# A change to a kernel

A Trainium2 kernel in Tile for eight cores. Each change is traced through the code before it is run; then its result is given, and at the end why.

## The inputs

From the reference program:

~~~python
D_MODEL = 1024
BATCH = 1
SEQ = 256
DEPTH = 2
CTX_LEN = 256
GRID_W = 64
N_HEADS = 8
HEAD_DIM = 64
ATT_W = N_HEADS * HEAD_DIM
WIN_ROWS = 8
WIN_COLS = 16
HY_W = 512
HY_ORDER = 2
HY_SHORT = 3
HY_EMB = 33
HY_BANDS = (HY_EMB - 1) // 2
HY_FILT = 64
HY_DECAY_TARGET = 1e-2
HY_FAST_PCT = 0.3
HY_SLOW_PCT = 1.5
HY_MAX_DECAY = math.log(HY_DECAY_TARGET) / HY_FAST_PCT
HY_MIN_DECAY = math.log(HY_DECAY_TARGET) / HY_SLOW_PCT
HY_DECAY_SHIFT = 0.05
PROJ_W = 3 * ATT_W + 3 * HY_W + 2 * D_MODEL
D_FF = 2816
N_EXPERTS = 8
TOP_K = 2
N_DENSE = (DEPTH + 1) // 2
N_MOE = DEPTH // 2
N_MOD = 6
EPS = 1e-6
kernel_name = "hybrid_na_hyena_moe_dit_block"
~~~

The reference program's inputs, by name, type and shape, before any split over the cores:

~~~text
x: bfloat16 [1, 256, 1024]
c: bfloat16 [1, 1024]
ctx: bfloat16 [1, 256, 1024]
c_ctx: bfloat16 [1024]
w_mod: bfloat16 [2, 1024, 6144]
b_mod: bfloat16 [2, 6144]
norm1_g: bfloat16 [2, 1024]
norm2_g: bfloat16 [2, 1024]
w_in: bfloat16 [2, 1024, 5120]
rpb: bfloat16 [2, 8, 15, 31]
hy_conv_w: bfloat16 [2, 3, 1536]
hy_conv_b: bfloat16 [2, 1536]
hy_w1: bfloat16 [2, 33, 64]
hy_b1: bfloat16 [2, 64]
hy_w2: bfloat16 [2, 64, 64]
hy_b2: bfloat16 [2, 64]
hy_w3: bfloat16 [2, 64, 1024]
hy_freq: bfloat16 [2, 2, 64]
hy_bias: bfloat16 [2, 2, 512]
w_pa: bfloat16 [2, 512, 1024]
w_pb: bfloat16 [2, 512, 1024]
w_o: bfloat16 [2, 1024, 1024]
ffn_w1: bfloat16 [1, 1024, 2816]
ffn_w3: bfloat16 [1, 1024, 2816]
ffn_w2: bfloat16 [1, 2816, 1024]
moe_router: bfloat16 [1, 1024, 8]
moe_w1: bfloat16 [1, 8, 1024, 2816]
moe_w3: bfloat16 [1, 8, 1024, 2816]
moe_w2: bfloat16 [1, 8, 2816, 1024]
final_g: bfloat16 [1024]
~~~

## The kernel

This version passes the check below. Parts that the changes do not touch are left out, as marked.

~~~python
import math
import numpy as np
import ml_dtypes
from contextlib import ExitStack
from concourse import mybir
import concourse.bass as bass
BF = mybir.dt.bfloat16
F32 = mybir.dt.float32
F16 = mybir.dt.float16
F32R = mybir.dt.float32r
ACT = mybir.ActivationFunctionType
ALU = mybir.AluOpType
AX = mybir.AxisListType
G8 = [list(range(8))]
EPS = 1e-6
C8 = ("core_a", "core_b", "hbm")
NEG = -1e30
FSET = {"fw1", "fw3", "fw2", "ysl", "ysc", "ogc", "mgc", "PTc", "cvb2c", "zxc",
        "ht1c", "ht2c", "hYc", "hzc", "oc", "m1c", "m2c", "mc", "ft1l", "fs1l", "ft3l", "ft1c", "fs1c", "ft3c",
        "ffgl", "ffgc", "prc0", "prc1"}
def input_shard_spec():
    return {
# ... lines 23 to 37 left out
def _bf(a):
    return np.ascontiguousarray(np.asarray(a, np.float32).astype(ml_dtypes.bfloat16))
def _h(a):
    return np.ascontiguousarray(np.asarray(a, np.float32).astype(np.float16))
def _f(a):
    return np.ascontiguousarray(np.asarray(a, np.float32))
def _tables():
    t = np.arange(256)[:, None].astype(np.float64)
# ... lines 46 to 58 left out
    rates = np.abs(np.linspace(hmin, hmax, 1024, dtype=np.float32))
    win = np.exp(-dist[:, None] * rates[None, :]) + 0.05
    win = win.reshape(2, 128, 2, 8, 64).transpose(3, 1, 0, 2, 4).reshape(8, 128, 256)
    col = np.arange(64)
    c0 = np.clip(col - 8, 0, 48)
# ... lines 64 to 67 left out
    tri = (np.arange(128)[:, None] <= np.arange(128)[None, :]).astype(np.float32)
    oh = np.repeat(np.eye(8)[:, None, :], 128, 1)
    blk = np.concatenate([ident, tri, mask], 1)
    return dict(blk=_bf(blk), blh=_h(np.concatenate([ident, cF], 1)), cI=_h(cI), cZ=_f(z.T), cW=_bf(win), oh=_f(oh))
def kernel(tc, ins, outs):
    with ExitStack() as es:
        _body(tc, ins, outs, es)
def _body(tc, ins, outs, es):
    nc = tc.nc
    V, S, P, T = nc.vector, nc.scalar, nc.gpsimd, nc.tensor
    dma = nc.sync.dma_start
    tb = _tables()
    dr = {k: nc.inline_tensor(v, name="tab_" + k) for k, v in tb.items()}
    pid = nc.sync.partition_id()
    pm = es.enter_context(tc.sbuf_pool(name="main", bufs=1))
    ps = es.enter_context(tc.psum_pool(name="ps", bufs=1))
    dpool = es.enter_context(tc.tile_pool(name="dr", bufs=1, space=bass.MemoryType.DRAM))
    pools = {}
    def mt(shape, dt=BF, name="t", tag=None, pool=None):
        tag = tag or name
        pool = pool or pools.get("F" if tag in FSET else None, pm)
        return pool.tile(shape, dt, name=name, tag=tag)
    def pt(name="mm", shape=(128, 512), dt=F32, bufs=5):
        return ps.tile(list(shape), dt, name=name, tag=name, bufs=bufs)
    def ptr(shape, dt=BF):
        return ps.tile(list(shape), dt, name="tr", tag="tr", bufs=3)
    epool_cm = tc.sbuf_pool(name="early", bufs=1)
    ep = epool_cm.__enter__()
    def et(shape, dt=BF, name="t"):
        return ep.tile(shape, dt, name=name, tag=name)
    adma = nc.scalar.dma_start
    PI = math.pi
    craw = et([128, 2], BF, "craw")
    dma(out=craw[:, 0:1], in_=ins["c"].rearrange("o p -> p o"))
    dma(out=craw[:, 1:2], in_=ins["c_ctx"].rearrange("(p o) -> p o", o=1))
    wmf = ins["w_mod"]
    wm0 = et([128, 2048], BF, "wm0")
    dma(out=wm0[:], in_=wmf[0, :, 0:2048])
    xt = et([128, 4, 1024], BF, "xt")
    def load_x(s):
        dma(out=xt[:, 2 * s:2 * s + 2, :], in_=ins[("x", "ctx")[s]][0].rearrange("(t p) d -> p t d", p=128))
# ... lines 109 to 116 left out
    cF = blh[:, 128:896].rearrange("p (t f) -> p t f", t=2)
    rows = et([128, 128], BF, "rows")
    warm = et([128, 2], F32, "warm")
    V.memset(warm[:], 0.0)
    adma(out=blk[:], in_=dr["blk"][:, :])
    S.activation(warm[:], warm[:], ACT.Silu)
    cs = mt([128, 2], F16, "cs")
    csi = S.activation(cs[:], craw[:], ACT.Silu)
    after_cs = ExitStack()
    after_cs.enter_context(tc.issue_after(csi.ins))
    adma(out=rows[0:96, :], in_=ins["b_mod"].rearrange("l (j p) -> (l j) p", p=128))
    adma(out=rows[96:112, :], in_=ins["norm1_g"].rearrange("l (j p) -> (l j) p", p=128))
    adma(out=rows[112:128, :], in_=ins["norm2_g"].rearrange("l (j p) -> (l j) p", p=128))
    adma(out=blh[:, 0:128], in_=dr["blh"][:, 0:128])
    rp = et([30, 128], BF, "rp")
    V.memset(rp[:], 0.0)
    adma(out=rp[:, 48:79], in_=ins["rpb"].rearrange("l h r c -> (l h r) c"))
    after_cs.close()
    cZ = et([33, 256], F32, "cZ")
    dma(out=cZ[:], in_=dr["cZ"][:, :])
    hfrow = et([4, 128], BF, "hfrow")
    dma(out=hfrow[0:1, :], in_=ins["hy_b1"].rearrange("l f -> (l f)").rearrange("(o f) -> o f", o=1))
    dma(out=hfrow[1:2, :], in_=ins["hy_b2"].rearrange("l f -> (l f)").rearrange("(o f) -> o f", o=1))
    dma(out=hfrow[2:4, :].rearrange("o (l f) -> o l f", l=2), in_=ins["hy_freq"].rearrange("l o f -> o l f"))
    hw1b = et([33, 2, 64], BF, "hw1b")
    dma(out=hw1b[:], in_=ins["hy_w1"].rearrange("l k f -> k l f"))
    hw2b = et([128, 128], BF, "hw2b")
    V.memset(hw2b[:], 0.0)
    for l in range(2):
        dma(out=hw2b[l * 64:l * 64 + 64, l * 64:l * 64 + 64], in_=ins["hy_w2"][l])
    win = [et([128, 8, 640], BF, "win0"), mt([128, 8, 640], BF, "win1")]
    PIECES = [(0, 1536, 64), (64, 0, 64), (128, 2048, 64), (192, 512, 64), (256, 2560, 64), (320, 1024, 64),
              (384, 3072, 128), (512, 4096, 128)]
    def load_win(l):
        wv = ins["w_in"][l].rearrange("(k p) f -> p k f", p=128)
        for d0, s0, w in PIECES:
            dma(out=win[l][:, :, d0:d0 + w], in_=wv[:, :, bass.ds(pid * w + s0, w)])
    load_win(0)
    hw3b = et([128, 2, 64], BF, "hw3b")
    for l in range(2):
        dma(out=hw3b[l * 64:l * 64 + 64], in_=ins["hy_w3"][l].rearrange("k (o c) -> k o c", o=2)[:, :, bass.ds(pid * 64, 64)])
    cW = et([128, 2, 128], BF, "cW")
    dma(out=cW[:], in_=dr["cW"][bass.ds(pid, 1), :, :].rearrange("o p (t f) -> p (o t) f", t=2))
    hrow = et([24, 64], BF, "hrow")
    dma(out=hrow[0:18, :], in_=ins["hy_conv_w"].rearrange("l j (s c) -> (l j s) c", s=3)[:, bass.ds(pid * 64, 64)])
    dma(out=hrow[18:24, :], in_=ins["hy_conv_b"].rearrange("l (s c) -> (l s) c", s=3)[:, bass.ds(pid * 64, 64)])
    hbr = et([1, 4, 64], BF, "hbr")
    dma(out=hbr[:], in_=ins["hy_bias"].rearrange("l o c -> (l o) c").rearrange("(u a) c -> u a c", u=1)[:, :, bass.ds(pid * 64, 64)])
    cbt = mt([128, 6, 64], BF, "cbt")
    dma(out=cbt[:], in_=ins["hy_conv_b"].rearrange("l (s c) -> (l s) c", s=3).rearrange("(u a) c -> u a c", u=1)
        [:, :, bass.ds(pid * 64, 64)].to_broadcast([128, 6, 64]))
    dma(out=blh[:, 128:896], in_=dr["blh"][:, 128:896])
    rpd = dpool.tile([30, 64, 128], BF, name="rpd")
    dma(out=rpd[:, :, :], in_=rp[:].unsqueeze(1).to_broadcast([30, 64, 128]))
    cI = mt([96, 4, 256], F16, "cI")
    dma(out=cI[:], in_=dr["cI"][:, :].rearrange("p (q f) -> p q f", q=4))
    oh = mt([128, 8], F32, "oh")
    dma(out=oh[:], in_=dr["oh"][bass.ds(pid, 1), :, :].rearrange("o p e -> p (o e)"))
    xo = et([128, 4, 128], BF, "xo")
    for s, nm in enumerate(("x", "ctx")):
        dma(out=xo[:, 2 * s:2 * s + 2, :],
            in_=ins[nm][0].rearrange("(t p) d -> p t d", p=128)[:, :, bass.ds(pid * 128, 128)])
    bm = mt([128, 2, 2, 256], BF, "bm")
    def load_bm(l):
        for r in range(4):
            base = rpd[:, :, :]
            src = bass.AP(base.tensor, base.offset + (l * 15 + 7 - r) * 8192 + 63, [[127, 64], [8192, 4], [1, 64]])
            p0 = (r % 2) * 64
            dma(out=bm[p0:p0 + 64, l, r // 2, :].rearrange("p (i k) -> p i k", i=4), in_=src)
    mw1 = mt([128, 8, 2816], BF, "mw1")
    for i in range(1, 6):
        dma(out=mw1[:, i, 0:2048], in_=wmf[i // 3, :, (i % 3) * 2048:(i % 3 + 1) * 2048])
    load_bm(0)
    wpab = [None, None]
    wo = [None, None]
    def load_merge(l):
        wpab[l] = mt([128, 8, 128], BF, "wpab")
        wo[l] = mt([128, 8, 128], BF, "wo")
        dma(out=wpab[l][0:64], in_=ins["w_pb"][l].rearrange("(r c) f -> c r f", c=64))
        dma(out=wpab[l][64:128], in_=ins["w_pa"][l].rearrange("(r c) f -> c r f", c=64))
        dma(out=wo[l][:], in_=ins["w_o"][l].rearrange("(k p) f -> p k f", p=128))
    FT = [(0, 128), (128, 128), (256, 96)]
    wq, wdone = [], []
    info = mybir.DependencyInfo(mybir.DependencyClass.Sync, mybir.DependencyReason.DATA)
    def wflush(n, gate):
        for i in range(min(n, len(wq))):
            d, src = wq.pop(0)
            ins_ = dma(out=d, in_=src)
            if len(wdone) > 1:
                tc.add_manual_dep(ins_.ins, wdone[-2].ins.name, info, reason="weight queue")
            if i < 2 and gate is not None:
                tc.add_manual_dep(ins_.ins, gate.ins.name, info, reason="weight gate")
            wdone.append(ins_)
    def allgather(dst, src, pat="R p f -> S p R f", stream=None):
        with tc.collective(replica_groups=G8, shared_outs=[dst], sems=1, stream=stream) as cc:
            (recv,) = cc.sems
            inc = cc.remote_dma_broadcast_einops(dst, src, remote_sem=recv, repeat=pat)
            return cc.wait_inc(recv, inc, acquire=[dst])
    def alltoall(dst, src, pat="R p S f -> S p R f", stream=None):
        with tc.collective(replica_groups=G8, shared_outs=[dst], sems=1, stream=stream) as cc:
            (recv,) = cc.sems
            inc = cc.remote_dma_broadcast_einops(dst, src, remote_sem=recv, rearrange=pat)
            cc.wait_inc(recv, inc, acquire=[dst])
    def tt(e, out, a, b, op):
        return e.tensor_tensor(out=out, in0=a, in1=b, op=op)
    def ts(e, out, a, s1, op0, s2=None, op1=None):
        if op1 is None:
            return e.tensor_scalar(out=out, in0=a, scalar1=s1, scalar2=None, op0=op0)
        return e.tensor_scalar(out=out, in0=a, scalar1=s1, scalar2=s2, op0=op0, op1=op1)
    def stt(out, a, sc, b, op0, op1):
        return V.scalar_tensor_tensor(out=out, in0=a, scalar=sc, in1=b, op0=op0, op1=op1)
    mhalf = mt([128, 1], F32, "mhalf")
    V.memset(mhalf[:], -0.5)
    def rpow(out, a):
        return P.tensor_tensor(out=out, in0=a, in1=mhalf[:].to_broadcast(list(a.shape)), op=ALU.pow)
    M, A, SUB = ALU.mult, ALU.add, ALU.subtract
    def act(out, in_, f, **kw):
        return S.activation(out, in_, f, **kw)
    onesq = mt([128, 128], BF, "onesq")
    V.memset(onesq[:], 1.0)
# ... lines 237 to 239 left out
    E = mybir.EngineType
# ... lines 241 to 243 left out
    for j in range(16):
        T.matmul(mp[:, 2 * j:2 * j + 2], lhsT=wm0[:, j * 128:(j + 1) * 128], rhs=cs[:], start=True, stop=True)
    ms0 = et([128, 32], F32, "ms0")
    V.tensor_copy(ms0[:], mp[:, 0:32])
    mg0 = et([128, 8, 32], F32, "mg0")
    allgather(mg0[:], ms0[:])
    V.tensor_copy(identf[:], ident)
    h1 = et([128, 8, 512], F16, "h1")
    ss = mt([128, 4], F32, "ss")
    xn = et([128, 4, 1024], F16, "xn")
    scr = win[1][:].rearrange("p k f -> p (k f)")
    rs = mt([128, 4], F32, "rs")
    def norm_rs(s):
        q0, q1 = 2 * s, 2 * s + 1
        act(scr[:, s * 2048:s * 2048 + 1024], xt[:, q0, :], ACT.Square, accum_out=ss[:, q0:q0 + 1])
        V.scalar_tensor_tensor(out=scr[:, s * 2048 + 1024:s * 2048 + 2048], in0=xt[:, q1, :], scalar=1.0, in1=xt[:, q1, :],
                               op0=M, op1=M, accum_out=ss[:, q1:q1 + 1])
        c2 = slice(2 * s, 2 * s + 2)
        ts(V, rs[:, c2], ss[:, c2], 1.0 / 1024, M, EPS, A)
        rpow(rs[:, c2], rs[:, c2])
    def norm_xn(s):
        for q in (2 * s, 2 * s + 1):
            ts(V, xn[:, q, :], xt[:, q, :], rs[:, q:q + 1], M)
    norm_rs(0)
    trp = ptr([128, 128])
    T.transpose(trp[:], rows[:], ident)
    bT = mt([128, 128], F32, "bT")
    V.tensor_copy(bT[:], trp[:])
    norm_rs(1)
    norm_xn(0)
    Mod = mt([128, 2, 48, 2], F32, "Mod")
    red0 = et([128, 32], F32, "red0")
    V.tensor_reduce(out=red0[:], in_=mg0[:].rearrange("p r c -> p c r"), axis=AX.X, op=A)
    tt(V, Mod[:, 0, 0:16, :], red0[:].rearrange("p (j s) -> p j s", s=2),
       bT[:, 0:16].unsqueeze(2).to_broadcast([128, 16, 2]), A)
    g1T = [bT[:, 96 + 8 * l:104 + 8 * l] for l in range(2)]
    A10 = mt([128, 8, 2], F32, "A10")
    stt(A10[:], Mod[:, 0, 8:16, :], 1.0, g1T[0].unsqueeze(2).to_broadcast([128, 8, 2]), A, M)
    def h1_tile(s, k):
        tp = ptr([128, 256], F16)
        for q in range(2):
            T.transpose(tp[:, q * 128:(q + 1) * 128], xn[:, 2 * s + q, k * 128:(k + 1) * 128], identh)
        o = h1[:, k, s * 256:(s + 1) * 256]
        if k % 2 == 0:
            ts(V, o, tp[:], A10[:, k, s:s + 1], M, Mod[:, 0, k, s:s + 1], A)
        else:
            act(o, tp[:], ACT.Identity, scale=A10[:, k, s:s + 1], bias=Mod[:, 0, k, s:s + 1])
    hfp = ptr([128, 4])
    T.transpose(hfp[:], hfrow[:], ident[0:4, 0:4])
# ... lines 293 to 295 left out
    tt(V, fb[:], hf[:, 0:2], hf[:, 2:4], M)
    hw1 = et([33, 128], F32, "hw1")
    P.tensor_copy(hw1[:], hw1b[:].rearrange("k l f -> k (l f)"))
    hw2 = et([128, 128], F32, "hw2")
    P.tensor_copy(hw2[:], hw2b[:])
    def sine(dst, psrc, o):
        arg = et([128, 256], F32, "sarg")
        ts(V, arg[:], psrc, hf[:, 2 + o:3 + o], M, fb[:, o:o + 1], A)
        kk = et([128, 256], F32, "skk")
        ts(V, kk[:], arg[:], 1.0 / (2 * PI), M, 12582912.0, A)
        ts(V, kk[:], kk[:], 12582912.0, SUB, -2 * PI, M)
        tt(V, arg[:], arg[:], kk[:], A)
        ts(V, arg[:], arg[:], 3.1415925, ALU.min, -3.1415925, ALU.max)
        act(dst, arg[:], ACT.Sin)
    fa1 = et([128, 256], F32, "fa1")
    fa2 = et([128, 256], F32, "fa2")
    fp1 = pt()
    T.matmul(fp1[:, 0:256], lhsT=hw1[:], rhs=cZ[:], start=True, stop=True)
# ... lines 314 to 318 left out
    def conv_consts():
        hp = ptr([64, 24])
        T.transpose(hp[:], hrow[:], ident[0:24, 0:24])
        V.tensor_copy(hc[:], hp[:])
        hv = hc[:, 0:18].rearrange("p (j s) -> p j s", s=3)[:, :, 2]
        ts(V, hv, hv, 1.0 / 64, M)
        hv = hc[:, 18:24].rearrange("p (j s) -> p j s", s=3)[:, :, 2]
        ts(V, hv, hv, 1.0 / 64, M)
        for l in range(2):
            tt(P, dgc[:, 9 * l:9 * l + 9, :], identh[0:64, 0:64].unsqueeze(1).to_broadcast([64, 9, 64]),
               hc[:, 9 * l:9 * l + 9].unsqueeze(2).to_broadcast([64, 9, 64]), M)
    dgc = mt([64, 18, 64], F16, "dgc")
    HA = mt([96, 2, 2, 4, 64], F16, "HA")
    HB = mt([96, 2, 2, 4, 64], F16, "HB")
    hw3 = et([128, 128], F32, "hw3")
    P.tensor_copy(hw3[:], hw3b[:].rearrange("k o c -> k (o c)"))
    hw = et([128, 2, 2, 128], F16, "fhw")
    def filters(l):
        if True:
            p3 = pt()
            for q in range(2):
                T.matmul(p3[:, q * 128:(q + 1) * 128], lhsT=fa2[l * 64:l * 64 + 64, q * 128:(q + 1) * 128],
                         rhs=hw3[l * 64:l * 64 + 64, :], start=True, stop=True)
            tt(V, hw[:, l].rearrange("p t f -> p (t f)"), p3[:, 0:256], cW[:].rearrange("p t f -> p (t f)"), M)
            tt(V, hw[0:1, l, 1, :], hw[0:1, l, 1, :], hbr[:, 2 * l:2 * l + 2, :].rearrange("u o c -> u (o c)"), A)
        if True:
            p4 = pt()
            for q in range(4):
                for t2 in range(2):
                    T.matmul(p4[0:96, q * 128:(q + 1) * 128], lhsT=cF[:, t2, q * 96:(q + 1) * 96], rhs=hw[:, l, t2, :],
                             start=(t2 == 0), stop=(t2 == 1))
            pv = p4[0:96, :].rearrange("p (q o c) -> p o q c", q=4, o=2)
            for d in range(2):
                act(HA[:, l, :, 2 * d:2 * d + 2, :], pv[:, :, 0:2, :], ACT.Copy, scale=1.0 / 16)
            act(HB[:, l, :, 2:4, :], pv[:, :, 2:4, :], ACT.Copy, scale=1.0 / 16)
            act(HB[:, l, :, 0:2, :], pv[:, :, 2:4, :], ACT.Copy, scale=-1.0 / 16)
    def mask_bias(l):
        for qt in range(2):
            tt(V, bm[:, l, qt, :].rearrange("p (i k) -> p i k", i=4),
               bm[:, l, qt, :].rearrange("p (i k) -> p i k", i=4),
               cmask.unsqueeze(1).to_broadcast([128, 4, 64]), ALU.min)
    xres = [mt([128, 256], F32, "xr0"), mt([128, 256], F32, "xr1")]
    def own_x():
        for s in range(2):
            tp = ptr([128, 256])
            for q in range(2):
                T.transpose(tp[:, q * 128:(q + 1) * 128], xo[:, 2 * s + q, :], ident)
            act(xres[s][:], tp[:], ACT.Copy)
    mw3a = mt([128, 4, 2816], BF, "mw3a")
    mg1 = mw3a[:, 0, 0:2560].bitcast(F32)
    ms1 = mw3a[:, 1, 0:320].bitcast(F32)
    tmpo = mw3a[:, 1, 512:896].bitcast(F32)
    ownM = mt([128, 2, 6, 2], F32, "ownM")
    ownG = mt([128, 4], F32, "ownG")
    oA = mt([128, 3, 2], F32, "oA")
    hg = mt([128, 2, 2], F32, "hg")
    sh20 = mt([128, 8, 2], F16, "sh20")
    sh11 = mt([128, 8, 2], F16, "sh11")
    sh2 = mt([128, 8], F32, "sh2")
    def mods_rest():
        mp2 = pt()
        for i in range(1, 6):
            for j in range(16):
                n = (i - 1) * 16 + j
                T.matmul(mp2[:, 2 * n:2 * n + 2], lhsT=mw1[:, i, j * 128:(j + 1) * 128], rhs=cs[:], start=True, stop=True)
        V.tensor_copy(ms1, mp2[:, 0:160])
        mv = mg1.rearrange("p (r c) -> p r c", r=8)
        allgather(mv, ms1)
        for h in (4, 2, 1):
            tt(P, mv[:, 0:h, :], mv[:, 0:h, :], mv[:, h:2 * h, :], A)
        tt(P, Mod[:].rearrange("p l j s -> p (l j) s")[:, 16:96, :], mv[:, 0, :].rearrange("p (j s) -> p j s", s=2),
           bT[:, 16:96].unsqueeze(2).to_broadcast([128, 80, 2]), A)
        P.tensor_copy(sh20[:], Mod[:, 0, 24:32, :])
        P.tensor_copy(sh11[:], Mod[:, 1, 0:8, :])
        P.tensor_copy(sh2[:], Mod[:, 1, 24:32, 0])
        def pick(out, prod, n):
            for h in (4, 2):
                tt(P, prod[:, :, 0:h], prod[:, :, 0:h], prod[:, :, h:2 * h], A)
            tt(P, out, prod[:, :, 0], prod[:, :, 1], A)
        tv = tmpo.rearrange("p (a e) -> p a e", e=8)
        tt(P, tv.rearrange("p (a s) e -> p a s e", s=2),
           Mod[:].rearrange("p l (m k) s -> p (l m) s k", k=8),
           oh[:].unsqueeze(1).unsqueeze(1).to_broadcast([128, 12, 2, 8]), M)
        pick(ownM[:].rearrange("p l m s -> p (l m s)"), tv, 24)
        tg = tv[:, 0:4, :]
        tt(P, tg, bT[:, 96:128].rearrange("p (a e) -> p a e", e=8), oh[:].unsqueeze(1).to_broadcast([128, 4, 8]), M)
        pick(ownG[:], tg, 4)
        for l in range(2):
            ts(P, hg[:, l, :], ownM[:, l, 2, :], 16.0, M)
        for i, (l, m, gi) in enumerate(((0, 4, 2), (1, 1, 1), (1, 4, 3))):
            ts(P, oA[:, i, :], ownM[:, l, m, :], 1.0, A, ownG[:, gi:gi + 1], M)
    def scale_q(l):
        ts(P, win[l][:, :, 64:128], win[l][:, :, 64:128], 0.125, M)
    def cw(l, j, s):
        i = (l * 3 + j) * 3 + s
        return hc[:, i:i + 1]
    def cb(l, s):
        return hc[:, 18 + 3 * l + s:19 + 3 * l + s]
    NAMES = ("l", "c")
    U = [[mt([128, 258], F16, f"u{m}{n}") for m in range(3)] for n in NAMES]
    for us in U:
        for ut in us:
            P.memset(ut[0:64, 0:1], 0.0)
            P.memset(ut[0:64, 257:258], 0.0)
    def proj_u(l, s, m, rhs, rstd=None, bias=None, full=True):
        lo = 0 if full else 64
        sl = slice(lo, 128)
        pp = pt()
        for k in range(8):
            mm = T.matmul(pp[sl, 0:256], lhsT=win[l][:, k, m * 128 + lo:(m + 1) * 128], rhs=rhs(k),
                          start=(k == 0), stop=(k == 7))
        ut = U[s][m][:, 1:257]
        if rstd is None:
            act(ut[sl, :], pp[sl, 0:256], ACT.Copy)
        else:
            rv = rstd()
            tmp = mt([128, 256], F16, f"utmp{NAMES[s]}", tag=f"utmp{m % 2}")
            tt(V, tmp[sl, :], pp[sl, 0:256], rv[sl, :], M)
            act(ut[sl, :], tmp[sl, :], ACT.Identity, bias=bias[sl, m, s:s + 1])
        return mm
    G = [[mt([128, 256], F16, f"g{m}{n}") for m in (3, 4)] for n in NAMES]
    def proj_g(l, s, m, rhs, rstd=None, bias=None):
        pp = pt()
        for k in range(8):
            T.matmul(pp[:, 0:256], lhsT=win[l][:, k, m * 128:(m + 1) * 128], rhs=rhs(k),
                     start=(k == 0), stop=(k == 7))
        gt = G[s][m - 3]
        if rstd is None:
            act(gt[:], pp[:, 0:256], ACT.Tanh, scale=0.5)
        else:
            tmp = mt([128, 256], F32, f"gtmp{NAMES[s]}")
            tt(V, tmp[:], pp[:, 0:256], rstd()[:], M)
            act(gt[:], tmp[:], ACT.Tanh, scale=0.5, bias=bias[:, m, s:s + 1])
        ts(V, gt[:], gt[:], 1.0, A, (1.0 / 32, 2.0)[m - 3], M)
    def UV(s):
        return [U[s][m][:, 1:257] for m in range(3)]
    def vtok(u2, s):
        n = NAMES[s]
        tp = ptr([128, 2, 64], F16)
        for q in range(2):
            T.transpose(tp[:, q, :], u2[64:128, q * 128:(q + 1) * 128], identh[64:128, 64:128])
        vt = mt([128, 2, 64], F16, f"vt{n}")
        act(vt[:], tp[:], ACT.Copy)
        return vt
    def attention(l, s, u, kv, o):
        n = NAMES[s]
        nk = len(kv)
        w = 256 * nk
        PT = mt([128, 2 * nk, 256], F16, f"PT{n}")
        sps, prs = [], []
        for qt in range(2):
            sp = pt()
            qs = u[0][64:128, qt * 128:(qt + 1) * 128]
            for b in range(nk):
                loc = (s == 0 and b == 0)
                T.matmul(sp[:, b * 256:(b + 1) * 256], lhsT=qs, rhs=kv[b][0][64:128, :], start=True, stop=not loc)
                if loc:
                    T.matmul(sp[:, 0:256], lhsT=ident, rhs=bm[:, l, qt, :], start=False, stop=True)
            nmx = mt([128, 1], F32, f"nmx{n}{qt}")
            V.tensor_reduce(out=nmx[:], in_=sp[:, 0:w], axis=AX.X, op=ALU.max, negate=True)
            den = mt([128, 1], F32, f"den{n}{qt}")
            pr = mt([128, 512], F16, f"pr{n}{qt}")
            act(pr[:, 0:w], sp[:, 0:w], ACT.Exp, bias=nmx[:], accum_out=den[:])
            prs.append((pr, den))
        yield
        for qt in range(2):
            pr, den = prs[qt]
            rd = mt([128, 1], F32, f"rd{n}{qt}")
            V.reciprocal(rd[:], den[:])
            ts(V, pr[:, 0:w], pr[:, 0:w], rd[:], M)
        yield
        for qt in range(2):
            pr, den = prs[qt]
            tp = ptr([128, 2 * nk, 128], F16)
            for kt in range(2 * nk):
                T.transpose(tp[:, kt, :], pr[:, kt * 128:(kt + 1) * 128], identh)
            act(PT[:, :, qt * 128:(qt + 1) * 128], tp[:], ACT.Copy)
        yield
        op = pt()
        for kt in range(2 * nk):
            T.matmul(op[64:128, 0:256], lhsT=kv[kt // 2][1][:, kt % 2, :], rhs=PT[:, kt, :],
                     start=(kt == 0), stop=(kt == 2 * nk - 1))
        act(o[64:128, :], op[64:128, 0:256], ACT.Copy)
    def hyena(l, s, o):
        n = NAMES[s]
        u0, u1, u2 = U[s]
        tap = lambda j, i: dgc[:, (l * 3 + j) * 3 + i, :]
        cp = pt()
        for i, ui in ((0, u0), (1, u1)):
            for q in range(2):
                for j in range(3):
                    T.matmul(cp[:, (2 * i + q) * 64:(2 * i + q + 1) * 64], lhsT=ui[0:64, q * 128 + j:q * 128 + j + 128],
                             rhs=tap(j, i), start=(j == 0), stop=(j == 2))
        zx = mt([128, 2, 2, 64], F16, f"zx{n}")
        for i in range(2):
            tt(V, zx[:, i], cp[:, i * 128:(i + 1) * 128].rearrange("p (q c) -> p q c", q=2),
               cbt[:, 3 * l + i, :].unsqueeze(1).to_broadcast([128, 2, 64]), A)
        c2 = pt()
        for j in range(3):
            T.matmul(c2[0:64, 0:256], lhsT=tap(j, 2), rhs=u2[0:64, j:j + 256], start=(j == 0), stop=(j == 2))
        x2 = mt([64, 256], F16, f"cvb2{n}")
        act(x2[:], c2[0:64, 0:256], ACT.Identity, bias=cb(l, 2))
        yield
        zt = zx[:, 0]
        for od in range(2):
            up = pt()
            for q in range(6):
                qq = q % 4
                for t2 in range(2):
                    T.matmul(up[0:96, q * 64:(q + 1) * 64], lhsT=cF[:, t2, qq * 96:(qq + 1) * 96], rhs=zt[:, t2, :],
                             start=(t2 == 0), stop=(t2 == 1))
            t1 = mt([96, 256], F16, f"ht1{n}")
            t2_ = mt([96, 256], F16, f"ht2{n}")
            Y = mt([96, 4, 64], F16, f"hY{n}")
            tt(V, t1[:], up[0:96, 0:256], HA[:, l, od].rearrange("p q c -> p (q c)"), M)
            tt(V, t2_[:], up[0:96, 128:384], HB[:, l, od].rearrange("p q c -> p (q c)"), M)
            tt(V, Y[:].rearrange("p q c -> p (q c)"), t1[:], t2_[:], A)
            yield
            yp = pt()
            if od == 0:
                for t2 in range(2):
                    for q in range(4):
                        T.matmul(yp[:, t2 * 64:(t2 + 1) * 64], lhsT=cI[:, q, t2 * 128:(t2 + 1) * 128], rhs=Y[:, q, :],
                                 start=(q == 0), stop=(q == 3))
                z2 = mt([128, 2, 64], F16, f"hz{n}")
                tt(V, z2[:], yp[:, 0:128].rearrange("p (q c) -> p q c", q=2), zx[:, 1], M)
                zt = z2
                yield
            else:
                for q in range(4):
                    T.matmul(yp[0:64, 0:256], lhsT=Y[:, q, :], rhs=cI[:, q, :], start=(q == 0), stop=(q == 3))
                tt(V, o[0:64, :], yp[0:64, 0:256], x2[:], M)
    def drive(*gens):
        gens = list(gens)
        while gens:
            for g in list(gens):
                try:
                    next(g)
                except StopIteration:
                    gens.remove(g)
    def merge(l, s, o, gate):
        n = NAMES[s]
        g = G[s]
        og = mt([128, 8, 256], F16, f"og{n}")
        allgather(og[:], o[:], stream=n)
        yield
        pb, pa = pt(), pt()
# ... lines 566 to 574 left out
        mg = mt([128, 8, 256], F16, f"mg{n}")
        allgather(mg[:], m[:], stream=n)
        yield
        pw = pt()
# ... lines 579 to 581 left out
    XS = [None, None]
    def send_x(s, scale):
# ... lines 584 to 586 left out
        act(sq[:], xres[s][:], ACT.Square)
        ts(V, xa[:, 0:256], xres[s][:], scale, M)
        sp = pt()
        for q in range(2):
            T.matmul(sp[:, q:q + 1], lhsT=sq[:, q * 128:(q + 1) * 128], rhs=onesq[:, 0:1], start=True, stop=True)
        V.tensor_copy(xa[:, 256:258], sp[:, 0:2])
        xg = mt([128, 8, 258], BF, f"xg{n}")
        allgather(xg[:], xa[:], stream=n)
        memo = []
        def rstd():
            if memo:
                return memo[0]
            r2 = mt([128, 2], F32, f"r2{n}")
            V.tensor_reduce(out=r2[:], in_=xg[:, :, 256:258].rearrange("p r c -> p c r"), axis=AX.X, op=A)
            ts(V, r2[:], r2[:], 1.0 / 1024, M, EPS, A)
            rpow(r2[:], r2[:])
            dgr = mt([128, 2, 128], F32R, f"dgr{n}", tag="dgr")
            for q in range(2):
                ts(V, dgr[:, q, :], identf[:], r2[:, q:q + 1], M)
            rb = pt()
            T.matmul(rb[:, 0:256], lhsT=onesr[:], rhs=dgr[:].rearrange("p q t -> p (q t)"), start=True, stop=True)
            rv = mt([128, 256], F32, f"rstd{n}")
            act(rv[:], rb[:, 0:256], ACT.Copy)
            memo.append(rv)
            return rv
        XS[s] = (xg[:, :, 0:256], rstd)
    def ffn0(s, bias):
        n = NAMES[s]
        xg, rstd = XS[s]
        gt = mt([128, 3, 256], BF, f"ffg{n}")
        for i, (o, w) in enumerate(FT):
            p1, p3 = pt(), pt()
            for k in range(8):
                mm = T.matmul(p1[0:w, 0:256], lhsT=fw1[:, k, o:o + w], rhs=xg[:, k, :], start=(k == 0), stop=(k == 7))
            for k in range(8):
                T.matmul(p3[0:w, 0:256], lhsT=fw3[:, k, o:o + w], rhs=xg[:, k, :], start=(k == 0), stop=(k == 7))
            if s == 0 and i == 0:
                wflush(12, mm)
            rv = rstd()
            t1 = mt([128, 256], F32, f"ft1{n}")
            s1 = mt([128, 256], F32, f"fs1{n}")
            t3 = mt([128, 256], F32, f"ft3{n}")
            tt(V, t1[0:w, :], p1[0:w, 0:256], rv[0:w, :], M)
            act(s1[0:w, :], t1[0:w, :], ACT.Silu, bias=bias[0:w, i, s:s + 1])
            tt(V, t3[0:w, :], p3[0:w, 0:256], rv[0:w, :], M)
            stt(gt[0:w, i, :], t3[0:w, :], bias[0:w, 3 + i, s:s + 1], s1[0:w, :], A, M)
            yield
        ys = mt([128, 8, 256], BF, f"ys{n}")
        for d2 in range(4):
            pp = pt()
            for h in range(2):
                dk = 2 * d2 + h
                for i, (o, w) in enumerate(FT):
                    T.matmul(pp[:, h * 256:(h + 1) * 256], lhsT=fw2[0:w, i, dk * 128:(dk + 1) * 128],
                             rhs=gt[0:w, i, :], start=(i == 0), stop=(i == 2))
            dst = ys[:, 2 * d2:2 * d2 + 2, :].rearrange("p a b -> p (a b)")
            if d2 % 2 == 0:
                act(dst, pp[:], ACT.Copy)
            else:
                V.tensor_copy(dst, pp[:])
        yr = mt([128, 8, 256], BF, f"og{n}")
        alltoall(yr[:], ys[:], stream=n)
        yield
        pp = pt()
        for r in range(8):
            T.matmul(pp[:, 0:256], lhsT=ident, rhs=yr[:, r, :], start=(r == 0), stop=(r == 7))
        stt(xres[s][:], pp[:, 0:256], own(0, 5, s), xres[s][:], M, A)
    def tail0(s, o, bias):
        yield from merge(0, s, o, hg[:, 0, s:s + 1])
        send_x(s, oA[:, 0, s:s + 1])
        yield
        yield from ffn0(s, bias())
        send_x(s, oA[:, 1, s:s + 1])
    def own(l, m, s):
        return ownM[:, l, m, s:s + 1]
    def bias_cols(w, cols, shift, name):
        bp = pt()
        for i, (wt, o, wd) in enumerate(cols):
            for k in range(8):
                T.matmul(bp[0:wd, 2 * i:2 * i + 2], lhsT=wt[:, k, o:o + wd], rhs=shift[:, k, :],
                         start=(k == 0), stop=(k == 7))
        b = mt([128, len(cols), 2], F32, name)
        nn = len(cols)
        V.memset(b[:], 0.0)
        for i, (wt, o, wd) in enumerate(cols):
            V.tensor_copy(b[0:wd, i, :], bp[0:wd, 2 * i:2 * i + 2])
        return b
    def run(g, n=1):
        for _ in range(n):
            next(g, None)
    scale_q(0)
    hs = lambda s: (lambda k: h1[:, k, s * 256:(s + 1) * 256])
    ol = mt([128, 256], F16, "ol")
# ... lines 680 to 691 left out
    proj_u(0, 1, 1, hs(1))
    filters(0)
    proj_u(0, 1, 2, hs(1))
    vc = vtok(UV(1)[2], 1)
    vl = vtok(UV(0)[2], 0)
    mask_bias(0)
    run(hyl)
    atl = attention(0, 0, UV(0), [(UV(0)[1], vl), (UV(1)[1], vc)], ol)
    run(atl)
    proj_u(0, 1, 0, hs(1))
    run(hyl)
    proj_g(0, 0, 3, hs(0))
    run(atl)
    run(hyl)
    proj_g(0, 0, 4, hs(0))
    run(atl)
    run(hyl)
    run(atl)
    bfs = []
    tl, tcx = tail0(0, ol, lambda: bfs[0]), tail0(1, oc, lambda: bfs[0])
    run(tl)
    proj_g(0, 1, 3, hs(1))
    proj_g(0, 1, 4, hs(1))
    mods_rest()
    filters(1)
    own_x()
    load_merge(0)
    load_win(1)
    load_bm(1)
    rt = mt([128, 8], BF, "rt")
    dma(out=rt[:], in_=ins["moe_router"][0])
    epool_cm.__exit__(None, None, None)
    fpool_cm = tc.sbuf_pool(name="fpool", bufs=1, reuse_waits="tile")
    pools["F"] = fpool_cm.__enter__()
    fw1 = mt([128, 8, 352], BF, "fw1")
    fw3 = mt([128, 8, 352], BF, "fw3")
    fw2 = mt([128, 3, 1024], BF, "fw2")
    dma(out=fw1[:], in_=ins["ffn_w1"][0].rearrange("(k p) f -> p k f", p=128))
    dma(out=fw3[:], in_=ins["ffn_w3"][0].rearrange("(k p) f -> p k f", p=128))
    for i, (o, n) in enumerate(FT):
        dma(out=fw2[0:n, i, :], in_=ins["ffn_w2"][0, o:o + n, :])
    w1v = ins["moe_w1"][0, 0].rearrange("(k p) f -> p k f", p=128)
    w3v = ins["moe_w3"][0, 0].rearrange("(k p) f -> p k f", p=128)
    HF = 1408
    for k in range(8):
        for h in range(2):
            wq.append((mw1[:, k, h * HF:(h + 1) * HF], w1v[:, k, h * HF:(h + 1) * HF]))
    for k in range(4):
        for h in range(2):
            wq.append((mw3a[:, k, h * HF:(h + 1) * HF], w3v[:, k, h * HF:(h + 1) * HF]))
    hyc = hyena(0, 1, oc)
    atc = attention(0, 1, UV(1), [(UV(1)[1], vc)], oc)
    run(hyc)
    run(atc)
    run(tl)
    run(hyc)
    run(atc, 2)
    run(hyc)
    run(atc)
    run(hyc)
    run(tl)
    run(hyc)
    run(tcx)
    bfs.append(bias_cols(None, [(fw1, o, w) for o, w in FT] + [(fw3, o, w) for o, w in FT], sh20, "bf0"))
    mask_bias(1)
    scale_q(1)
    run(tl)
    run(tcx)
    run(tl)
    run(tl)
    run(tcx)
    run(tl)
    run(tcx, 3)
    bp1 = bias_cols(None, [(win[1], m * 128, 128) for m in range(5)], sh11, "bp1")
    ts(V, bp1[:, 3:5, :], bp1[:, 3:5, :], 0.5, M)
    run(tl)
    run(tcx)
    load_merge(1)
    rl_ = lambda k: XS[0][0][:, k, :]
    rc_ = lambda k: XS[1][0][:, k, :]
    ol = mt([128, 256], F16, "ol")
    for m in range(3):
        mm = proj_u(1, 0, m, rl_, XS[0][1], bp1)
        if m == 0:
            mm0 = mm
    run(tcx)
    fpool_cm.__exit__(None, None, None)
    del pools["F"]
    lp = es.enter_context(tc.sbuf_pool(name="late", bufs=1, reuse_waits="tile"))
    mw3b = lp.tile([128, 4, 2816], BF, name="mw3b")
    for k in range(4):
        for h in range(2):
            wq.append((mw3b[:, k, h * HF:(h + 1) * HF], w3v[:, 4 + k, h * HF:(h + 1) * HF]))
    mw2 = lp.tile([128, 22, 1024], BF, name="mw2")
    w2v = ins["moe_w2"][0, 0].rearrange("(k p) f -> p k f", p=128)
    for k in range(22):
        wq.append((mw2[:, k, :], w2v[:, k, :]))
    wflush(20, mm0)
    hyl = hyena(1, 0, ol)
    run(hyl, 2)
    for m in (3, 4):
        proj_g(1, 0, m, rl_, XS[0][1], bp1)
        run(hyl)
    vl = vtok(UV(0)[2], 0)
    for m in (1, 2):
        proj_u(1, 1, m, rc_, XS[1][1], bp1, full=False)
    run(hyl)
    vc = vtok(UV(1)[2], 1)
    drive(attention(1, 0, UV(0), [(UV(0)[1], vl), (UV(1)[1], vc)], ol))
    for _ in merge(1, 0, ol, hg[:, 1, 0:1]):
        pass
    manual.close()
    x3 = xres[0]
    shb = mt([128, 128], BF, "shb")
    ts(V, shb[:], onesq[:], own(1, 3, 0), M)
    xa = mt([128, 256], BF, "xal")
    ts(V, xa[:], x3[:], oA[:, 2, 0:1], M)
    sq = mt([128, 256], BF, "sql")
    act(sq[:], x3[:], ACT.Square)
# ... lines 811 to 817 left out
    rg = mt([128, 8, 26], F32, "rg")
    allgather(rg[:], rl[:], stream="l")
    tp = ptr([128, 2, 128])
    for q in range(2):
# ... lines 822 to 824 left out
    xtg = mt([128, 8, 2, 128], BF, "xgl")
    allgather(xtg[:].rearrange("p r a b -> p r (a b)"), xtk[:], stream="l")
    rr = mt([128, 26], F32, "rr")
    V.tensor_reduce(out=rr[:], in_=rg[:].rearrange("p r c -> p c r"), axis=AX.X, op=A)
    rstd = mt([128, 2], F32, "rst2")
    ssv = rr[:, 0:18].rearrange("p (t c) -> p t c", t=2)
    ts(V, rstd[:], ssv[:, :, 8], 1.0 / 1024, M, EPS, A)
    rpow(rstd[:], rstd[:])
    lg = mt([128, 2, 8], F32, "lg")
# ... lines 834 to 836 left out
    for q in range(2):
        stt(lg[:, q, :], ssv[:, q, 0:8], rstd[:, q:q + 1], rr[:, 18:26], M, A)
        V.max(m8[:, q, :], lg[:, q, :])
    tt(V, l8[:], lg[:], oh[:].unsqueeze(1).to_broadcast([128, 2, 8]), M)
    V.tensor_reduce(out=lo[:], in_=l8[:], axis=AX.X, op=A)
    msk = mt([128, 2], F32, "msk")
# ... lines 843 to 849 left out
    act(gw[:], dd[:], ACT.Tanh, scale=0.5)
    ts(V, gw[:], gw[:], 0.5, M, 0.5, A)
    tt(V, gw[:], gw[:], msk[:], M)
    rm = mt([128, 2], F32, "rm")
# ... lines 854 to 864 left out
    io = mt([128, 256], F32, "io", tag="dgr")
    P.iota(io[:], pattern=[[1, 256]], base=1, channel_multiplier=0, allow_small_or_imprecise_dtypes=True)
    Pg = mt([128, 2, 256], BF, "Pg", tag="rstdl")
    Pw = mt([128, 2, 256], BF, "Pw", tag="m1l")
    for q in range(2):
        ts(V, Pg[:, q, :], io[:], pos[:, q:q + 1], ALU.is_equal, rm[:, q:q + 1], M)
        ts(V, Pw[:, q, :], io[:], pos[:, q:q + 1], ALU.is_equal, gw[:, q:q + 1], M)
    hgT = mt([128, 8, 128], BF, "hgT", tag="PTl")
    sgt = mt([128, 4, 128], F32, "sgt", tag="wpab")
# ... lines 874 to 925 left out
    EC = 96
# ... lines 927 to 959 left out
    dma(out=gf[:], in_=fg.rearrange("(o d) -> o d", o=1).to_broadcast([128, 1024]))
# ... lines 961 to 971 left out
        dma(out=ov[:, q, :], in_=fin[:, q, :])
~~~

## The check

Each version is built for the chip and then run in the instruction-level simulator with its race detector on. The run must end, and the outputs must be finite and agree with the reference within bounds. A version can fail by a data race, a semaphore race, a deadlock, NaN or inf, wrong values, a read of memory that it has not written, or a refusal by the build. The simulator fills memory that was never written with NaN and refuses most reads of bytes that still belong to an earlier tile. Tile gives a tile its slot at its first write; tiles of one tag take their slots in the order in which the code first writes them, while other ready work may be reordered; a deadlock over slots is found when the kernel is built.

## Change 1, to the kernel above

~~~diff
--- before.py
+++ after.py
@@ -128,9 +128,10 @@
     adma(out=rows[96:112, :], in_=ins["norm1_g"].rearrange("l (j p) -> (l j) p", p=128))
     adma(out=rows[112:128, :], in_=ins["norm2_g"].rearrange("l (j p) -> (l j) p", p=128))
     adma(out=blh[:, 0:128], in_=dr["blh"][:, 0:128])
-    rp = et([30, 128], BF, "rp")
+    rp = et([14, 128], BF, "rp")
     V.memset(rp[:], 0.0)
-    adma(out=rp[:, 48:79], in_=ins["rpb"].rearrange("l h r c -> (l h r) c"))
+    for l in range(2):
+        adma(out=rp[l * 7:l * 7 + 7, 48:79], in_=ins["rpb"][l, 0, 4:11, :])
     after_cs.close()
     cZ = et([33, 256], F32, "cZ")
     dma(out=cZ[:], in_=dr["cZ"][:, :])
@@ -147,11 +148,21 @@
     win = [et([128, 8, 640], BF, "win0"), mt([128, 8, 640], BF, "win1")]
     PIECES = [(0, 1536, 64), (64, 0, 64), (128, 2048, 64), (192, 512, 64), (256, 2560, 64), (320, 1024, 64),
               (384, 3072, 128), (512, 4096, 128)]
-    def load_win(l):
+    def win_piece(l, i):
         wv = ins["w_in"][l].rearrange("(k p) f -> p k f", p=128)
-        for d0, s0, w in PIECES:
-            dma(out=win[l][:, :, d0:d0 + w], in_=wv[:, :, bass.ds(pid * w + s0, w)])
-    load_win(0)
+        d0, s0, w = PIECES[i]
+        return win[l][:, :, d0:d0 + w], wv[:, :, bass.ds(pid * w + s0, w)]
+    def load_win(l, i0, i1):
+        for i in range(i0, i1):
+            d, src = win_piece(l, i)
+            dma(out=d, in_=src)
+    load_win(0, 0, 6)
+    rpd = dpool.tile([2, 7, 64, 128], BF, name="rpd")
+    def load_rpd():
+        for l in range(2):
+            dma(out=rpd[l], in_=rp[l * 7:l * 7 + 7, :].unsqueeze(1).to_broadcast([7, 64, 128]))
+    load_rpd()
+    load_win(0, 6, 8)
     hw3b = et([128, 2, 64], BF, "hw3b")
     for l in range(2):
         dma(out=hw3b[l * 64:l * 64 + 64], in_=ins["hy_w3"][l].rearrange("k (o c) -> k o c", o=2)[:, :, bass.ds(pid * 64, 64)])
@@ -166,8 +177,6 @@
     dma(out=cbt[:], in_=ins["hy_conv_b"].rearrange("l (s c) -> (l s) c", s=3).rearrange("(u a) c -> u a c", u=1)
         [:, :, bass.ds(pid * 64, 64)].to_broadcast([128, 6, 64]))
     dma(out=blh[:, 128:896], in_=dr["blh"][:, 128:896])
-    rpd = dpool.tile([30, 64, 128], BF, name="rpd")
-    dma(out=rpd[:, :, :], in_=rp[:].unsqueeze(1).to_broadcast([30, 64, 128]))
     cI = mt([96, 4, 256], F16, "cI")
     dma(out=cI[:], in_=dr["cI"][:, :].rearrange("p (q f) -> p q f", q=4))
     oh = mt([128, 8], F32, "oh")
@@ -179,14 +188,21 @@
     bm = mt([128, 2, 2, 256], BF, "bm")
     def load_bm(l):
         for r in range(4):
-            base = rpd[:, :, :]
-            src = bass.AP(base.tensor, base.offset + (l * 15 + 7 - r) * 8192 + 63, [[127, 64], [8192, 4], [1, 64]])
+            base = rpd[:, :, :, :]
+            src = bass.AP(base.tensor, base.offset + (l * 7 + 3 - r) * 8192 + 63, [[127, 64], [8192, 4], [1, 64]])
             p0 = (r % 2) * 64
             dma(out=bm[p0:p0 + 64, l, r // 2, :].rearrange("p (i k) -> p i k", i=4), in_=src)
+    load_bm(0)
     mw1 = mt([128, 8, 2816], BF, "mw1")
-    for i in range(1, 6):
-        dma(out=mw1[:, i, 0:2048], in_=wmf[i // 3, :, (i % 3) * 2048:(i % 3 + 1) * 2048])
-    load_bm(0)
+    mw3a = mt([128, 4, 2816], BF, "mw3a")
+    def wm_piece(i):
+        return mw1[:, i, 0:2048], wmf[i // 3, :, (i % 3) * 2048:(i % 3 + 1) * 2048]
+    for i in (1, 2):
+        d, src = wm_piece(i)
+        dma(out=d, in_=src)
+    fw1 = mw1[:, 0, :].rearrange("p (k f) -> p k f", k=8)
+    fw3 = mw1[:, 6, :].rearrange("p (k f) -> p k f", k=8)
+    fw2 = [mw3a[:, 2, 0:1024], mw3a[:, 2, 1024:2048], mw3a[:, 3, 0:1024]]
     wpab = [None, None]
     wo = [None, None]
     def load_merge(l):
@@ -195,7 +211,12 @@
         dma(out=wpab[l][0:64], in_=ins["w_pb"][l].rearrange("(r c) f -> c r f", c=64))
         dma(out=wpab[l][64:128], in_=ins["w_pa"][l].rearrange("(r c) f -> c r f", c=64))
         dma(out=wo[l][:], in_=ins["w_o"][l].rearrange("(k p) f -> p k f", p=128))
+    load_merge(0)
     FT = [(0, 128), (128, 128), (256, 96)]
+    dma(out=fw1, in_=ins["ffn_w1"][0].rearrange("(k p) f -> p k f", p=128))
+    dma(out=fw3, in_=ins["ffn_w3"][0].rearrange("(k p) f -> p k f", p=128))
+    for i, (o, n) in enumerate(FT):
+        dma(out=fw2[i][0:n, :], in_=ins["ffn_w2"][0, o:o + n, :])
     wq, wdone = [], []
     info = mybir.DependencyInfo(mybir.DependencyClass.Sync, mybir.DependencyReason.DATA)
     def wflush(n, gate):
@@ -364,10 +385,9 @@
             for q in range(2):
                 T.transpose(tp[:, q * 128:(q + 1) * 128], xo[:, 2 * s + q, :], ident)
             act(xres[s][:], tp[:], ACT.Copy)
-    mw3a = mt([128, 4, 2816], BF, "mw3a")
-    mg1 = mw3a[:, 0, 0:2560].bitcast(F32)
-    ms1 = mw3a[:, 1, 0:320].bitcast(F32)
-    tmpo = mw3a[:, 1, 512:896].bitcast(F32)
+    mg1 = mw3a[:, 3, 1024:2560].bitcast(F32)
+    ms1 = mw3a[:, 2, 2048:2240].bitcast(F32)
+    tmpo = mw3a[:, 2, 2304:2560].bitcast(F32)
     ownM = mt([128, 2, 6, 2], F32, "ownM")
     ownG = mt([128, 4], F32, "ownG")
     oA = mt([128, 3, 2], F32, "oA")
@@ -375,38 +395,42 @@
     sh20 = mt([128, 8, 2], F16, "sh20")
     sh11 = mt([128, 8, 2], F16, "sh11")
     sh2 = mt([128, 8], F32, "sh2")
-    def mods_rest():
+    def mods(l, part):
+        np_ = len(part)
         mp2 = pt()
-        for i in range(1, 6):
+        for a, i in enumerate(part):
             for j in range(16):
-                n = (i - 1) * 16 + j
+                n = a * 16 + j
                 T.matmul(mp2[:, 2 * n:2 * n + 2], lhsT=mw1[:, i, j * 128:(j + 1) * 128], rhs=cs[:], start=True, stop=True)
-        V.tensor_copy(ms1, mp2[:, 0:160])
-        mv = mg1.rearrange("p (r c) -> p r c", r=8)
-        allgather(mv, ms1)
+        msv = ms1[:, 0:32 * np_]
+        V.tensor_copy(msv, mp2[:, 0:32 * np_])
+        mv = mg1[:, 0:256 * np_].rearrange("p (r c) -> p r c", r=8)
+        allgather(mv, msv)
+        j0 = (part[0] % 3) * 16
         for h in (4, 2, 1):
             tt(P, mv[:, 0:h, :], mv[:, 0:h, :], mv[:, h:2 * h, :], A)
-        tt(P, Mod[:].rearrange("p l j s -> p (l j) s")[:, 16:96, :], mv[:, 0, :].rearrange("p (j s) -> p j s", s=2),
-           bT[:, 16:96].unsqueeze(2).to_broadcast([128, 80, 2]), A)
-        P.tensor_copy(sh20[:], Mod[:, 0, 24:32, :])
-        P.tensor_copy(sh11[:], Mod[:, 1, 0:8, :])
-        P.tensor_copy(sh2[:], Mod[:, 1, 24:32, 0])
-        def pick(out, prod, n):
-            for h in (4, 2):
-                tt(P, prod[:, :, 0:h], prod[:, :, 0:h], prod[:, :, h:2 * h], A)
-            tt(P, out, prod[:, :, 0], prod[:, :, 1], A)
-        tv = tmpo.rearrange("p (a e) -> p a e", e=8)
-        tt(P, tv.rearrange("p (a s) e -> p a s e", s=2),
-           Mod[:].rearrange("p l (m k) s -> p (l m) s k", k=8),
-           oh[:].unsqueeze(1).unsqueeze(1).to_broadcast([128, 12, 2, 8]), M)
-        pick(ownM[:].rearrange("p l m s -> p (l m s)"), tv, 24)
-        tg = tv[:, 0:4, :]
+        tt(P, Mod[:, l, j0:48, :], mv[:, 0, :].rearrange("p (j s) -> p j s", s=2),
+           bT[:, 48 * l + j0:48 * l + 48].unsqueeze(2).to_broadcast([128, 48 - j0, 2]), A)
+        tv = tmpo[:, 0:96].rearrange("p (a e) -> p a e", e=8)
+        tt(P, tv.rearrange("p (m s) e -> p m s e", s=2), Mod[:, l].rearrange("p (m k) s -> p m s k", k=8),
+           oh[:].unsqueeze(1).unsqueeze(1).to_broadcast([128, 6, 2, 8]), M)
+        pick(ownM[:, l].rearrange("p m s -> p (m s)"), tv)
+        ts(P, hg[:, l, :], ownM[:, l, 2, :], 16.0, M)
+        for i, m, gi in (((0, 4, 2),), ((1, 1, 1), (2, 4, 3)))[l]:
+            ts(P, oA[:, i, :], ownM[:, l, m, :], 1.0, A, ownG[:, gi:gi + 1], M)
+        if l == 0:
+            P.tensor_copy(sh20[:], Mod[:, 0, 24:32, :])
+        else:
+            P.tensor_copy(sh11[:], Mod[:, 1, 0:8, :])
+            P.tensor_copy(sh2[:], Mod[:, 1, 24:32, 0])
+    def pick(out, prod):
+        for h in (4, 2):
+            tt(P, prod[:, :, 0:h], prod[:, :, 0:h], prod[:, :, h:2 * h], A)
+        tt(P, out, prod[:, :, 0], prod[:, :, 1], A)
+    def own_g():
+        tg = tmpo[:, 96:128].rearrange("p (a e) -> p a e", e=8)
         tt(P, tg, bT[:, 96:128].rearrange("p (a e) -> p a e", e=8), oh[:].unsqueeze(1).to_broadcast([128, 4, 8]), M)
-        pick(ownG[:], tg, 4)
-        for l in range(2):
-            ts(P, hg[:, l, :], ownM[:, l, 2, :], 16.0, M)
-        for i, (l, m, gi) in enumerate(((0, 4, 2), (1, 1, 1), (1, 4, 3))):
-            ts(P, oA[:, i, :], ownM[:, l, m, :], 1.0, A, ownG[:, gi:gi + 1], M)
+        pick(ownG[:], tg)
     def scale_q(l):
         ts(P, win[l][:, :, 64:128], win[l][:, :, 64:128], 0.125, M)
     def cw(l, j, s):
@@ -621,7 +645,7 @@
             for k in range(8):
                 T.matmul(p3[0:w, 0:256], lhsT=fw3[:, k, o:o + w], rhs=xg[:, k, :], start=(k == 0), stop=(k == 7))
             if s == 0 and i == 0:
-                wflush(12, mm)
+                wflush(19, mm)
             rv = rstd()
             t1 = mt([128, 256], F32, f"ft1{n}")
             s1 = mt([128, 256], F32, f"fs1{n}")
@@ -637,7 +661,7 @@
             for h in range(2):
                 dk = 2 * d2 + h
                 for i, (o, w) in enumerate(FT):
-                    T.matmul(pp[:, h * 256:(h + 1) * 256], lhsT=fw2[0:w, i, dk * 128:(dk + 1) * 128],
+                    T.matmul(pp[:, h * 256:(h + 1) * 256], lhsT=fw2[i][0:w, dk * 128:(dk + 1) * 128],
                              rhs=gt[0:w, i, :], start=(i == 0), stop=(i == 2))
             dst = ys[:, 2 * d2:2 * d2 + 2, :].rearrange("p a b -> p (a b)")
             if d2 % 2 == 0:
@@ -701,6 +725,8 @@
     proj_u(0, 1, 0, hs(1))
     run(hyl)
     proj_g(0, 0, 3, hs(0))
+    own_g()
+    mods(0, (1, 2))
     run(atl)
     run(hyl)
     proj_g(0, 0, 4, hs(0))
@@ -712,33 +738,29 @@
     run(tl)
     proj_g(0, 1, 3, hs(1))
     proj_g(0, 1, 4, hs(1))
-    mods_rest()
     filters(1)
     own_x()
-    load_merge(0)
-    load_win(1)
     load_bm(1)
     rt = mt([128, 8], BF, "rt")
     dma(out=rt[:], in_=ins["moe_router"][0])
     epool_cm.__exit__(None, None, None)
     fpool_cm = tc.sbuf_pool(name="fpool", bufs=1, reuse_waits="tile")
     pools["F"] = fpool_cm.__enter__()
-    fw1 = mt([128, 8, 352], BF, "fw1")
-    fw3 = mt([128, 8, 352], BF, "fw3")
-    fw2 = mt([128, 3, 1024], BF, "fw2")
-    dma(out=fw1[:], in_=ins["ffn_w1"][0].rearrange("(k p) f -> p k f", p=128))
-    dma(out=fw3[:], in_=ins["ffn_w3"][0].rearrange("(k p) f -> p k f", p=128))
-    for i, (o, n) in enumerate(FT):
-        dma(out=fw2[0:n, i, :], in_=ins["ffn_w2"][0, o:o + n, :])
     w1v = ins["moe_w1"][0, 0].rearrange("(k p) f -> p k f", p=128)
     w3v = ins["moe_w3"][0, 0].rearrange("(k p) f -> p k f", p=128)
     HF = 1408
-    for k in range(8):
+    def wrow(t, k, v, vk):
         for h in range(2):
-            wq.append((mw1[:, k, h * HF:(h + 1) * HF], w1v[:, k, h * HF:(h + 1) * HF]))
-    for k in range(4):
-        for h in range(2):
-            wq.append((mw3a[:, k, h * HF:(h + 1) * HF], w3v[:, k, h * HF:(h + 1) * HF]))
+            wq.append((t[:, k, h * HF:(h + 1) * HF], v[:, vk, h * HF:(h + 1) * HF]))
+    for i in (3, 4, 5):
+        wq.append(wm_piece(i))
+    for i in range(8):
+        wq.append(win_piece(1, i))
+    wrow(mw1, 7, w1v, 7)
+    for k in (1, 2):
+        wrow(mw1, k, w1v, k)
+    for k in (0, 1):
+        wrow(mw3a, k, w3v, k)
     hyc = hyena(0, 1, oc)
     atc = attention(0, 1, UV(1), [(UV(1)[1], vc)], oc)
     run(hyc)
@@ -754,14 +776,20 @@
     run(tcx)
     bfs.append(bias_cols(None, [(fw1, o, w) for o, w in FT] + [(fw3, o, w) for o, w in FT], sh20, "bf0"))
     mask_bias(1)
-    scale_q(1)
     run(tl)
     run(tcx)
     run(tl)
     run(tl)
     run(tcx)
     run(tl)
-    run(tcx, 3)
+    run(tcx, 1)
+    mods(1, (3, 4, 5))
+    run(tcx, 2)
+    for k in (3, 4, 5, 0, 6):
+        wrow(mw1, k, w1v, k)
+    for k in (2, 3):
+        wrow(mw3a, k, w3v, k)
+    scale_q(1)
     bp1 = bias_cols(None, [(win[1], m * 128, 128) for m in range(5)], sh11, "bp1")
     ts(V, bp1[:, 3:5, :], bp1[:, 3:5, :], 0.5, M)
     run(tl)
@@ -786,7 +814,7 @@
     w2v = ins["moe_w2"][0, 0].rearrange("(k p) f -> p k f", p=128)
     for k in range(22):
         wq.append((mw2[:, k, :], w2v[:, k, :]))
-    wflush(20, mm0)
+    wflush(36, mm0)
     hyl = hyena(1, 0, ol)
     run(hyl, 2)
     for m in (3, 4):
~~~

### Trace

1. The hunks in order.
 - `rp`: 30 rows become 14, filled by two DMAs on the ACT queue.
 - `load_win` is split through `win_piece`; `rpd` becomes `[2, 7, 64, 128]` and is written earlier.
 - `load_bm`: new row offset, and `load_bm(0)` moves ahead of the `mw1` loads.
 - `mw1` gets only pieces 1 and 2 at first; `mw3a` is created earlier; `fw1`, `fw3`, `fw2` become views of `mw1` rows 0 and 6 and `mw3a` rows 2 and 3; `load_merge(0)` and the ffn loads move early.
 - `mg1`, `ms1`, `tmpo` move inside `mw3a`.
 - `mods_rest` becomes `mods(l, part)`, `pick`, `own_g`.
 - `wflush(12)` becomes 19; `wflush(20)` becomes 36; `fw2` indexing changes.
 - The calls, the `wq` contents and `scale_q(1)` are rearranged.

2. Bias table. Old source row was `l * 15 + 7 - r` plus i, with r and i in 0..3, so rows 4 to 10 of 15. The new load takes `ins["rpb"][l, 0, 4:11, :]`, and `l * 7 + 3 - r` plus i gives 0 to 6. For r=0 old first row is 7, new row 3 is original row 7. For r=3, new row 0 is original row 4. The old shape of 30 rows for two layers of 15 rows means one head, so index 0 drops nothing. Highest element, l=1, r=0: 10·8192 + 63 + 127·63 + 3·8192 + 63 = 114623, below 14·8192 = 114688. In bounds and the same values.

3. Is `rpd` written before `load_bm`? `load_rpd()` sits among the `load_win(0, ...)` pieces; `load_bm(0)` follows in program order, and `load_bm(1)` much later. `rp` is memset over all 14 partitions before both ACT-queue DMAs, and `load_rpd` follows those. The Trainium skill says two DMAs are ordered only by a completion wait; here Tile emits it from the write-then-read on `rpd`. Closed.

4. Views. `mw1[:, 0, :]` has 2816 = 8·352 elements, so `k=8` fits `fw1` and `fw3`. `fw2` occupies row 2 at 0:2048 and row 3 at 0:1024 of `mw3a`. `mg1` is row 3, 1024:2560, 768 fp32; need 256·2 = 512, then 256·3 = 768. `ms1` is row 2, 2048:2240, 96 fp32; need 64, then 96. `tmpo` is 2304:2560, 128 fp32; `tv` uses 0:96, `tg` 96:128. No overlap with `fw2`. Start offsets (9472, 7680 and 7936 elements) are even, so fp32 alignment holds.

5. `mods(0, (1, 2))`: a=0,1, n runs 0 to 31, columns 0:64 of `mp2`. `j0` = 16; `Mod[:, 0, 16:48, :]` receives 32·2 = 64 values; `bT` slice is 16:48. `Mod[:, 0, 0:16]` was written earlier by VectorE. `mods(1, (3, 4, 5))`: n to 47, 96 columns, `j0` = 0, `Mod[:, 1, 0:48]`, `bT` 48:96. `tv` is 12 by 8, `pick` writes 12 values to `ownM[:, l]`. The `oA` triples give index 0 (m 4, g 2), 1 (m 1, g 1), 2 (m 4, g 3), as before. `own_g()` writes `ownG` before `mods(0)` reads it. All GpSimd operands lie in SBUF; the PSUM tile is read by VectorE only.

6. Do later readers see their values? `tail0` segments: two yields in `merge`, one after `send_x`, three in the ffn loop, one after `alltoall`, then the end. `tl` trips: #1 before `filters(1)`, #2 and #3 among the `hyc`/`atc` runs, #4 after `mask_bias(1)`, then #5, #6, #7, and #8 after `bp1`. `oA[:, 1]` is read in #8, after `mods(1)`. `tcx`: #1 before `bias_cols`, #2, #3, then #4 by `run(tcx, 1)`, `mods(1)`, #5 and #6, #7 after `tl` #8, #8 after `proj_u`. `hg[:, 0]`, `oA[:, 0]`, `sh20` and `own(0, 5, s)` come from `mods(0)`, called before `tl` #1. `sh11` precedes `bp1`.

7. Weight queue. Filled with 3 `wm_piece`, 8 `win_piece(1, i)`, then `mw1` row 7 (2), rows 1 and 2 (4), `mw3a` rows 0 and 1 (4): 21. `tl` #4 flushes 19: wm pieces 3 to 5, all of `win[1]`, `mw1` 7, 1, 2 and `mw3a` row 0. Two entries remain. `mods(1)`, `scale_q(1)` and `bp1` all come after #4, so their bytes have a writer first. Rows 1 and 2 were read by `mods(0)` earlier in program order, so Tile tracks that write after read; `scr`'s old use of `win[1]` likewise.

8. Second flush. 2 + 10 (`mw1` 3, 4, 5, 0, 6) + 4 (`mw3a` 2, 3) = 16, plus 8 `mw3b` and 22 `mw2` = 46. `wflush(36, mm0)` takes 16 + 8 + 12 and leaves 10 `mw2` rows. The old count left 54 − 12 − 20 = 22, drained in lines left out. `min(n, len(wq))` makes a shorter queue harmless, provided the unseen drain covered 22. All eight `mw1` rows and four `mw3a` rows appear exactly once.

9. Could the second flush overwrite live ffn weights? `fw1`/`fw3` are last read in `tcx` #6. `fw2` is last read in `tcx` #7, which is after the `wrow(mw3a, k, ...)` appends. But appending moves nothing; the DMA is issued at `wflush(36, mm0)`, after `tcx` #8. The first flush touches none of `mw1` 0, 3 to 6 or `mw3a` 2, 3, as counted in step 7. `mg1` and `tmpo` readers in `mods(1)` also precede it.

10. Can the flush chain stall? Each DMA after the first two depends on `wdone[-2]`, an earlier DMA, and the first two of each flush on `mm` or `mm0`, earlier matmuls. `mm` in `tl` #4 needs `fw1` and `xg`, neither behind the flush. `mods(1)` then waits on DMAs 0 to 2 of it, which depend only on that gate. No cycle appears.

11. PSUM slots. `mods` takes one `pt()` slot of five and drains it at once; at both call sites the suspended generators have consumed their `pt` tiles before yielding. For `tcx` after #4, `p1` and `p3` are read by VectorE before the `yield`.

12. Second use of `mg1` as a receive buffer: could a peer write while this core still reads `mods(0)` data? Both uses go through `tc.collective` with `shared_outs=[dst]`, whose peers wait for ready signals, and the destination bytes are tracked. Program order of collectives is identical on every core. How stream `None` mixes with streams "l" and "c" the Trainium skill does not say, though `mods_rest` already ran a `None` collective behind `run(tl)`'s "l" gather. In `mods(1)` both streams have earlier gathers, which is a similar mixture.

13. Space: `mw3a` stays in the main pool, and `fpool` loses three tiles, so demand falls. `load_merge(0)` early writes the first `wpab` and `wo` tiles; `load_merge(1)` follows `tcx` #3, the last `merge(0, ...)` read.

14. Weighing: row arithmetic, sub-buffers, generator order and queue counts all close. The riskiest new access is the overwrite of `mw3a` rows 2 and 3, holding `fw2` and the gather buffer; it is closed by `wflush(36, mm0)` standing after the last `run(tcx)`. The remaining doubt is the mixed streams and the unseen drain of ten rows. The forecast is a pass.

Verdict before the run: it passes the check (chance of passing: 83 in 100).

### Result

The version passed the check.

## Why change 1 passed

A near version produced NaN or inf:

~~~text
concourse.bass_interp.WorkerFailure: Worker process crashed during simulation: 1 (exit code 1), 2 (exit code 1), 3 (exit code 1), 4 (exit code 1), 5 (exit code 1), 6 (exit code 1), 7 (exit code 1), 8 (exit code 1)
Worker 1 raised bass_rust.NonfiniteError: the PE array's copy of I-1943's weights has 33 nan elements, 0.201416015625%
(The other workers' errors are in this exception's `raised`, and on stderr.)
~~~

From that version to this one:

~~~diff
--- before.py
+++ after.py
@@ -386,7 +386,7 @@
                 T.transpose(tp[:, q * 128:(q + 1) * 128], xo[:, 2 * s + q, :], ident)
             act(xres[s][:], tp[:], ACT.Copy)
-    mg1 = mw3a[:, 0, 0:2560].bitcast(F32)
-    ms1 = mw3a[:, 1, 0:320].bitcast(F32)
-    tmpo = mw3a[:, 1, 512:896].bitcast(F32)
+    mg1 = mw3a[:, 3, 1024:2560].bitcast(F32)
+    ms1 = mw3a[:, 2, 2048:2240].bitcast(F32)
+    tmpo = mw3a[:, 2, 2304:2560].bitcast(F32)
     ownM = mt([128, 2, 6, 2], F32, "ownM")
     ownG = mt([128, 4], F32, "ownG")
~~~

The easiest break is scratch memory sharing `mw3a` with streamed weights. `mods(1, (3, 4, 5))` runs after the first flush, and its gather writes 256·3 = 768 fp32, or 1536 bf16 positions, through `mg1`.

`wflush(19, mm)` issues 3 + 8 + 2 + 4 + 2 = 19 entries. The last two are `mw3a` row 0, so row 0 is final by then.

In the near version `mg1 = mw3a[:, 0, 0:2560]` puts the gather on that finished row, and nothing loads row 0 again. Each fp32 then reads as two bf16 values, and a low half has all exponent bits set about once in 256. A 128 by 128 tile has 8192 low halves, so about 32 are expected; the message reports 33, and 33/16384 is its 0.201416015625%. I-1943 is likely an expert matmul on row 0; its line is left out.

Here `mg1 = mw3a[:, 3, 1024:2560]`, with `ms1` and `tmpo` in row 2. Rows 2 and 3 are queued after `mods(1, ...)` and issued by `wflush(36, mm0)`, so the weights land last. The deciding rule comes from the code: the last write in program order must be the weight.

The kernel before the change kept `mg1` in row 0 safely because `mods_rest()` ran before any flush.

On a chip. No chip run of this version is shown, and a pass in the simulator leaves that open.

The trace in hindsight. Steps 7 and 9 decided it: row 0 of `mw3a` is in the first flush, rows 2 and 3 only in the second, and "`mg1` and `tmpo` readers in `mods(1)` also precede it".

Step 9 is false where it says "The first flush touches none of `mw1` 0, 3 to 6". The three `wm_piece` entries write `mw1[:, 3..5, 0:2048]`, as step 7 itself lists. Of those rows only 0 and 6 stay untouched, and they are the ones that hold `fw1` and `fw3`, so the conclusion stands.

The trip counts in step 6 rest on the partly left-out `merge`, and step 8 on an unseen drain of ten rows. The pass settles both doubts for the simulator, along with step 12's mixed streams.

To carry over. When scratch views share a tile with queued weight loads, count which rows each flush issues and check that every scratch write comes before the load of its own row.
